# A change to a kernel

A Trainium2 kernel in raw Bass. Each change is traced through the code before it is run; then its result is given, and at the end why.

## The inputs

From the reference program:

~~~python
D_MODEL = 1024
BATCH = 1
SEQ = 512
DEPTH = 1
DEC_BATCH = 8
DEC_SEQ = 4
PAST_LEN = 4096
PAGE_SIZE = 128
HEAD_DIM = 64
Q_BLOCK = 128
NSA_HEADS = 8
NSA_KV_GROUPS = 2
NSA_HPG = NSA_HEADS // NSA_KV_GROUPS
CMP_LEN = 32
CMP_STRIDE = 16
CMP_HIDDEN = 2 * HEAD_DIM
SLC_LEN = 64
SLC_TOPN = 16
SLC_Q_BLOCK = 64
NSA_WIN = 512
FORCE_BONUS = 1.0e4
RWKV_HEADS = 8
RWKV_W = RWKV_HEADS * HEAD_DIM
R_DECAY = 64
R_ICLR = 64
R_GATE = 128
SHIFT_W = 3 * RWKV_W + R_DECAY + R_ICLR + R_GATE
GN_EPS = 64e-5
DIL_CONFIGS = ((128, 1), (512, 4), (2048, 16))
DIL_HPG = 4
DIL_HEADS = DIL_HPG * len(DIL_CONFIGS)
DIL_W = DIL_HEADS * HEAD_DIM
FF_HIDDEN = -(-8 * D_MODEL // (3 * 256)) * 256
NSA_Q = NSA_HEADS * HEAD_DIM
NSA_KV = 2 * NSA_KV_GROUPS * HEAD_DIM
NSA_GATE = 3 * NSA_HEADS
IN_SPLITS = (NSA_Q, NSA_KV, NSA_KV, NSA_KV, NSA_GATE, SHIFT_W, DIL_W, DIL_W, DIL_W, 3 * D_MODEL)
IN_W = sum(IN_SPLITS)
DEEPNORM_ALPHA = (2 * DEPTH) ** 0.25
DEEPNORM_BETA = (8 * DEPTH) ** -0.25
~~~

The reference program's inputs, by name, type and shape:

~~~text
x_prompt: float32 [1, 512, 1024]
x_sample: float32 [8, 4, 1024]
cache_nsa_cmp: float32 [1, 320, 2, 2, 128, 64]
cache_nsa_slc: float32 [1, 320, 2, 2, 128, 64]
cache_nsa_win: float32 [1, 8, 2, 2, 512, 64]
state_rwkv: float32 [1, 8, 8, 64, 64]
state_rwkv_shift: float32 [1, 8, 1, 1792]
cache_dil0: float32 [1, 8, 2, 4, 128, 64]
cache_dil1: float32 [1, 8, 2, 4, 512, 64]
cache_dil2: float32 [1, 8, 2, 4, 2048, 64]
page_table: int32 [8, 32]
c_prompt: float32 [1, 1024]
c_sample: float32 [8, 1024]
w_ada: float32 [1, 1024, 6144]
b_ada: float32 [1, 6144]
w_in: float32 [1, 1024, 8472]
phi_w1: float32 [1, 2, 32, 64, 128]
phi_pe: float32 [1, 2, 32, 64]
phi_w2: float32 [1, 2, 128, 64]
rw_mu: float32 [1, 1792]
rw_w0: float32 [1, 512]
rw_w2: float32 [1, 64, 512]
rw_a0: float32 [1, 512]
rw_a2: float32 [1, 64, 512]
rw_g2: float32 [1, 128, 512]
rw_kk: float32 [1, 512]
rw_ka: float32 [1, 512]
rw_rk: float32 [1, 8, 64]
rw_gn_g: float32 [1, 512]
rw_gn_b: float32 [1, 512]
w_br_a: float32 [1, 512, 1024]
w_br_b: float32 [1, 512, 1024]
w_br_c: float32 [1, 256, 1024]
w_o: float32 [1, 1024, 1024]
ln1_g: float32 [1, 1024]
ln1_b: float32 [1, 1024]
ln2_g: float32 [1, 1024]
ln2_b: float32 [1, 1024]
w_ffn1: float32 [1, 1024, 5632]
w_ffn2: float32 [1, 2816, 1024]
~~~

## The kernel

This version passes the check below. Parts that the changes do not touch are left out, as marked.

~~~python
import math
from contextlib import ExitStack
import numpy as np
import concourse.bass as bass
from concourse import mybir
P = 128
D = 1024
KD = D // P
SEQ = 512
DB, DT = 8, 4
NS = DB * DT
NT = SEQ + NS
# ... lines 13 to 19 left out
SHIFT_W = 1792
# ... lines 21 to 25 left out
DIL = ((128, 1), (512, 4), (2048, 16))
# ... lines 27 to 32 left out
I32 = mybir.dt.int32
# ... lines 34 to 41 left out
TILE0 = {}
TILES = {}
GROUPS = []
_t = 0
for _n, _c, _w in SEGMENTS:
    TILE0[_n], TILES[_n] = _t, -(-_w // P)
    for _o in range(0, _w, 512):
        GROUPS.append((_c + _o, min(512, _w - _o), _t + _o // P))
    _t += -(-_w // P)
NTILE = _t
TM_TILES = [TILE0["kvc"] + i for i in range(6)] + [TILE0["kc"] + i for i in range(12)]
# ... lines 53 to 67 left out
        self.eng, self.sem, self.n = eng, sem, 0
# ... lines 69 to 82 left out
def sb_maker(nc, ctx, phase):
    return lambda name, shape, dt=F32: ctx.enter_context(nc.sbuf_tensor(f"{phase}_{name}", shape, dt))
def ps_maker(nc, ctx, phase):
    return lambda name, shape: ctx.enter_context(nc.psum_tensor(f"{phase}_{name}", shape, F32))
def conditioning(nc, a, m):
    with ExitStack() as ctx:
        sem, sb, ps = (f(nc, ctx, "ada") for f in (sem_maker, sb_maker, ps_maker))
        xtok = sb("xtok", [P, 5, D])
        hT = sb("hT", [P, KD, NT])
        xT = sb("xT", [P, KD, NT])
        c9 = sb("c9", [1 + DB, D])
        prow = sb("prow", [NPROW, P])
        wada = sb("wada", [P, KD, ADA_W])
        mm = sb("mm", [P, 512])
        cT = m["cT"]
        psx = ps("psx", [P, 2, 512])
# ... lines 99 to 105 stand in the diff
        vch, modulated, high = sem("vch"), sem("modulated"), sem("high")
        with nc.Block() as block:
            @block.sync
            def _(sp):
                sp.dma_start(c9[0:1, :], a["c_prompt"]).then_inc(loaded, 16)
                sp.dma_start(c9[1:1 + DB, :], a["c_sample"]).then_inc(loaded, 16)
                sp.dma_start(m["ident"][:, :], a["c_ident"]).then_inc(loaded, 16)
                for k in range(KD):
                    sp.dma_start(wada[:, k, :], a["w_ada"][0, k * P:(k + 1) * P, 0:ADA_W]).then_inc(w_in[k], 16)
# ... lines 115 to 120 stand in the diff
                        v = v.rearrange("h d -> (h d)")
# ... lines 122 to 134 stand in the diff
                for k in range(KD):
                    i = pe.transpose(psc[:, P + k * 9:P + k * 9 + 9], c9[:, k * P:(k + 1) * P], m["ident"][0:9, 0:9])
                i.then_inc(cps, 1)
                def turn(k):
                    if k >= 2:
                        pe.wait_ge(xev, k - 1)
                    for t in range(4):
                        i = pe.transpose(psx[:, k % 2, t * P:(t + 1) * P], xtok[:, t, k * P:(k + 1) * P], m["ident"][:, :])
                    i.then_inc(xps, 1)
                for k in range(KD):
                    if k == 4:
                        pe.wait_ge(xloaded, 32)
                        for j in range(KD):
                            i = pe.transpose(psd[:, j, :], xtok[0:NS, 4, j * P:(j + 1) * P], m["ident"][0:NS, 0:NS])
# ... lines 149 to 154 left out
                    pe.wait_ge(w_in[k], 16)
                    modulation_step(pe, psm[:, 0, :], cT, wada[:, k, :], k).then_inc(mps, 1)
                pe.wait_ge(cev, 1)
                pe.wait_ge(ploaded, 16 * (len(PROWS) + 1))
# ... lines 159 to 162 left out
            def _(dve):
                chain = Chain(dve, vch)
                chain(dve.memset(cT[:, :, :], 0.0))
                dve.wait_ge(cps, 1)
                dve.tensor_copy(cT[:, :, 0:1 + DB], psc[:, P:P + 72].rearrange("p (k c) -> p k c", k=KD)).then_inc(cev, 1)
                dve.wait_ge(cps, 2)
                chain(dve.tensor_copy(xT[:, :, SEQ:NT], psd[:, :, :]))
# ... lines 170 to 175 stand in the diff
                chain(dve.tensor_copy(m["prm"][:, :], psc[:, 0:NPROW]))
# ... lines 177 to 189 stand in the diff
    return i
def modulation_turn(pe, out, rows, ident):
    for i in range(4):
        t = pe.transpose(out[:, i * P:(i + 1) * P], rows[:, i * P:(i + 1) * P], ident[:, :])
    return t
def modulation_rows(dve, m, turned, t0):
    for j in range(4):
        r = dve.tensor_tensor(m["modT"][:, t0 + 4 * j:t0 + 4 * j + 4, :],
                              turned.rearrange("p (i j c) -> p j i c", i=4, j=4)[:, j, :, 0:1 + DB],
# ... lines 199 to 209 stand in the diff
    chain(dve.tensor_tensor(os, os, modT[:, shift:shift + KD, 1:9].unsqueeze(3).to_broadcast([P, KD, DB, DT]), ALU.add))
def split_high(eng, hi, x):
    return eng.tensor_copy(hi, x)
def split_low(eng, lo, x, hi):
    return eng.tensor_tensor(lo, x, hi.bitcast(F32), ALU.subtract)
def split_product(pe, out, w, x, first, last):
    parts = ((w[0], x[0]), (w[0], x[1]), (w[1], x[0]))
    for n, (l, r) in enumerate(parts):
        for h in range(2):
            i = pe.matmul(out[:, h, 0:HN], l, r[:, h * HN:(h + 1) * HN], start=(first and n == 0), stop=(last and n == 2))
    return i
def weave(*programs):
    heads = [[next(p), i, p] for i, p in enumerate(programs)]
    while heads:
        first = min(heads, key=lambda x: (x[0], x[1]))
        try:
            first[0] = next(first[2])
        except StopIteration:
            heads.remove(first)
def split_half(pe, out, w, x, first, last):
# ... lines 230 to 235 stand in the diff
    UNSTORED = ("kvc", "vc")
# ... lines 237 to 244 stand in the diff
        self.turns = sorted(self.token + self.shift + self.gates)
        self.stored_tiles = [n for n in range(len(self.tiles)) if n not in of("kvc") + of("vc")]
        self.w = sb("w", [P, self.NW, KD, P])
        self.wh, self.wl = sb("wh", [P, 2, KD, P], F32R), sb("wl", [P, 2, KD, P], F32R)
        self.o = sb("o", [P, 3, NT])
        self.tok = sb("tok", [P, 2, 5, P])
        self.pbs = sb("pbs", [NS + 1, 2, P])
# ... lines 252 to 258 stand in the diff
        self.tstored = [sem(f"ts{i}") for i in range(2)]
        self.sstored = [sem(f"ss{i}") for i in range(2)]
        self.gstored = sem("gs")
        self.ch = sem("ch")
    def at(self, n, k=0.0):
        return n - 14 if n < 14 else (n - 14 + k / KD) * PACE
# ... lines 265 to 267 left out
        return sum(2 if i in self.token or i in self.gates else 1 for i in self.turns if i < n)
    def sync(self, sp):
        a = self.a
# ... lines 271 to 282 stand in the diff
                load(n + self.NW)
            yield self.at(n, KD + 1)
            if n in self.stored_tiles:
# ... lines 286 to 290 left out
    def emit(self, sp, n):
        a, t = self.a, self.tiles[n][1]
        if n in self.token:
            i, c = self.token.index(n), TM_TILES.index(t) * P
            sp.wait_ge(self.kept, self.turn_mark(n) + 2)
# ... lines 296 to 300 left out
        else:
            f = self.shift.index(n)
            sp.wait_ge(self.kept, self.turn_mark(n) + 1)
# ... lines 304 to 306 left out
    def finish(self, sp):
        for s in range(3):
            sp.wait_ge(self.stored[s], 16 * len([n for n in self.stored_tiles if n % 3 == s]))
        for s in range(2):
            sp.wait_ge(self.tstored[s], 32 * (len(self.token) // 2))
            sp.wait_ge(self.sstored[s], 32 * (len(self.shift) // 2))
        sp.wait_ge(self.gstored, 16)
    def tensor(self, pe):
        ident, acc, o = self.m["ident"], self.acc, self.o
        def turn_prompt(n):
            rows = self.tiles[n][2]
            pe.wait_ge(self.evac, 2 * n + 2)
            if self.turn_mark(n):
                pe.wait_ge(self.kept, self.turn_mark(n))
# ... lines 321 to 323 left out
        def turn_sample(n):
            rows = self.tiles[n][2]
            pe.wait_ge(self.kept, self.turn_mark(n) + 1)
            pe.transpose(self.tb[0:NS, 0:rows], o[0:rows, n % 3, SEQ:NT], ident[0:rows, 0:rows]).then_inc(self.turned, 1)
        def turn_shift(n):
            pe.wait_ge(self.evac, 2 * n + 2)
            if self.turn_mark(n):
                pe.wait_ge(self.kept, self.turn_mark(n))
            pe.transpose(self.tb[0:NS + 1, 0:P], o[:, n % 3, SEQ - 1:NT], ident[:, :]).then_inc(self.turned, 1)
        for n, (c, t, rows) in enumerate(self.tiles):
            for k in range(KD):
                yield self.at(n, k)
                if k == 0:
                    pe.wait_ge(self.low, n + 1)
                for h in range(2):
                    if k == 0 and n:
                        pe.wait_ge(self.evac, 2 * n - 1 + h)
                    i = split_half(pe, acc[0:rows, h, 0:HN], (self.wh[:, n % 2, k, 0:rows], self.wl[:, n % 2, k, 0:rows]),
                                   (self.m["hh"][:, k, h * HN:(h + 1) * HN], self.m["hl"][:, k, h * HN:(h + 1) * HN]), k == 0, k == KD - 1)
# ... lines 343 to 352 left out
    def scalar(self, act):
        nc, m = self.nc, self.m
        def cast(n):
            rows = self.tiles[n][2]
            act.wait_ge(self.loaded[n % self.NW], 16 * (n // self.NW + 1))
            if n >= 2:
                act.wait_ge(self.done, 2 * (n - 1))
            nc.scalar.activation(self.wh[:, n % 2, :, 0:rows], self.w[:, n % self.NW, :, 0:rows], ACT.Copy).then_inc(self.high, 1)
        def keep_prompt(n):
# ... lines 362 to 374 left out
            x.then_inc(self.kept, 1)
        def keep_sample(n):
            act.wait_ge(self.turned, self.turn_mark(n) + 2)
            if n in self.token:
                i = self.token.index(n)
                nc.scalar.activation(self.tok[0:NS, i % 2, 4, :], self.tb[0:NS, 0:P], ACT.Copy).then_inc(self.kept, 1)
            else:
                nc.scalar.activation(self.gate[0:NS, 4, :], self.tb[0:NS, 0:24], ACT.Sigmoid).then_inc(self.kept, 1)
                act.sem_inc(self.sig, 1)
                act.wait_ge(self.kept, self.turn_mark(n) + 2)
# ... lines 385 to 387 left out
        for n, (c, t, rows) in enumerate(self.tiles):
# ... lines 389 to 400 left out
            for h in range(2):
                act.wait_ge(self.done, 2 * n + 1 + h)
                nc.scalar.activation(self.o[0:rows, n % 3, h * HN:(h + 1) * HN], self.acc[0:rows, h, 0:HN], ACT.Copy).then_inc(self.evac, 1)
    def vector(self, dve):
        for n, (c, t, rows) in enumerate(self.tiles):
            yield self.at(n - 1, -0.4) if n else self.at(0) - 0.9
            dve.wait_ge(self.high, n + 1)
            split_low(dve, self.wl[:, n % 2, :, 0:rows], self.w[:, n % self.NW, :, 0:rows], self.wh[:, n % 2, :, 0:rows]).then_inc(self.low, 1)
# ... lines 409 to 422 left out
        rows = TM[SEQ + b * DT:SEQ + (b + 1) * DT]
# ... lines 424 to 439 left out
    for name, w, heads, rows, cut in (("dil2", 2048, 8, 1, 28), ("dil1", 512, 8, 4, 4), ("win", 512, 4, 4, 4), ("dil0", 128, 8, 16, 1)):
# ... lines 441 to 446 left out
def shift_caches(eng, proj, a, copied):
    pieces = cache_pieces(a)
    first, last = 15, len(proj.tiles) - 2
# ... lines 450 to 469 left out
class Mixer:
    def __init__(self, nc, a, m, ctx, proj):
        sem, sb, ps = (f(nc, ctx, "rw") for f in (sem_maker, sb_maker, ps_maker))
# ... lines 473 to 502 left out
        self.consts, self.sht, self.ch, self.free = (sem(n) for n in ("consts", "sht", "ch", "free"))
        self.pbl, self.mixed, self.squashed, self.lora, self.lorad, self.squares, self.summed, self.rooted = (
            sem(n) for n in ("pbl", "mixed", "squashed", "lora", "lorad", "squares", "summed", "rooted"))
        self.bonused, self.bsum, self.cumd, self.exps, self.final, self.turned, self.tkept = (
            sem(n) for n in ("bonused", "bsum", "cumd", "exps", "final", "turned", "tkept"))
# ... lines 508 to 510 left out
        self.s0, self.x1, self.x1k, self.osp, self.ok, self.u, self.uk, self.sd, self.sk, self.od, self.oadd, self.cch = (
            sem(n) for n in ("s0", "x1", "x1k", "osp", "ok", "u", "uk", "sd", "sk", "od", "oadd", "cch"))
        self.mean, self.cen, self.var, self.std, self.gated, self.normed, self.nch, self.back, self.fin, self.fink = (
            sem(n) for n in ("mean", "cen", "var", "std", "gated", "normed", "nch", "back", "fin", "fink"))
    at = staticmethod(lambda h: (slice((h % 2) * 64, (h % 2) * 64 + 64), h // 2))
# ... lines 516 to 530 left out
    def sync(self, sp):
# ... lines 532 to 539 left out
        pt = a["PT"][TILE0["pb"] * P:TILE0["pb"] * P + SHIFT_W, :].rearrange("(n p) t -> p n t", p=P)
# ... lines 541 to 749 left out
        pos, at = self.pos, self.at
# ... lines 751 to 849 left out
        pos, at, C, S = self.pos, self.at, self.C, self.S
# ... lines 851 to 901 left out
    def state_scalar(self, act):
        c = Chain(act, self.sach)
        nc, C = self.nc, self.C
        for n in range(NCH):
# ... lines 906 to 910 left out
            nc.scalar.activation(self.U[cb, :], C[cb, 0], ACT.Copy, scale=-1.0).then_inc(self.uk, 1)
            act.wait_ge(self.osp, n + 1)
            nc.scalar.activation(self.m["obT"][:, :, n * CH:(n + 1) * CH], C[:, 1, 0:4 * CH].rearrange("p (f c) -> p f c", f=4),
                                 ACT.Copy).then_inc(self.ok, 1)
# ... lines 915 to 919 left out
    def state_vector(self, dve):
# ... lines 921 to 924 left out
        for c in range(NCH):
# ... lines 926 to 934 left out
            dve.tensor_tensor(S[:, :, :], S[:, :, :], self.gam[:, t % 2, :, c % 2:c % 2 + 1].to_broadcast([P, 4, HD]), ALU.mult).then_inc(self.sk, 1)
            yield self.c_at(c, 4.2)
            dve.wait_ge(self.od, c + 1)
            oc = self.m["obT"][:, :, c * CH:(c + 1) * CH]
            dve.tensor_tensor(oc, oc, f4(C[:, 1]), ALU.add).then_inc(self.oadd, 1)
    ORDER = (1, 2, 3, 4, 0)
# ... lines 941 to 1012 left out
class SampleRecurrence:
    HR = HD // 2
    HH = HR // 2
    def __init__(self, nc, a, m, ot, sem, sb):
# ... lines 1017 to 1024 left out
        self.loaded, self.ch, self.done, self.back = (sem(s) for s in ("sloaded", "sch", "sdone", "sback"))
    def load(self, sp):
        st, HR = self.a["state_rwkv"][0].rearrange("b h i j -> (b h) i j"), self.HR
        for ih in range(2):
            sp.dma_start(self.S[ih * 64:ih * 64 + 64], st[:, ih * HR:(ih + 1) * HR, :]).then_inc(self.loaded, 16)
            for b in range(DB):
                p0 = ih * 64 + b * 8
                rows = self.a["DQ"][b * DT:(b + 1) * DT]
                for t in range(DT):
                    sp.dma_start(self.q[t][p0:p0 + 8], rows[t, 0:5].rearrange("q (h d) -> h q d", h=8)).then_inc(self.loaded, 16)
                sp.dma_start(self.vs[p0:p0 + 8], rows[:, 5, :].rearrange("t (h d) -> h t d", h=8)[:, :, ih * HR:(ih + 1) * HR]).then_inc(self.loaded, 16)
    def vector(self, dve, start, pace):
# ... lines 1037 to 1040 left out
        for t in range(DT):
            r, d, k, kk, b = (self.q[t][:, j, :] for j in range(5))
            for i in range(2):
# ... lines 1044 to 1047 left out
                if t == 0 and i == 0:
                    dve.wait_ge(self.loaded, 16 * (2 + 2 * DB * (DT + 1)))
# ... lines 1050 to 1078 left out
def project_and_mix(nc, a, m):
    with ExitStack() as ctx:
        sem, sb = (f(nc, ctx, "rws") for f in (sem_maker, sb_maker))
        proj = Projection(nc, a, m, ctx)
# ... lines 1083 to 1103 left out
class Compression:
# ... lines 1105 to 1107 left out
    def __init__(self, nc, a, m, ctx):
        sem, sb, ps = (f(nc, ctx, "cmp") for f in (sem_maker, sb_maker, ps_maker))
# ... lines 1110 to 1112 left out
        self.rows = lambda h: P if h < 2 else SEQ // 16
# ... lines 1114 to 1116 left out
            self.mark.append(n)
            n += 2 * self.nhalf(s)
        self.w1h, self.w1l = sb("w1h", [P, 2, 16, P], F32R), sb("w1l", [P, 2, 16, P], F32R)
        self.w2 = sb("w2", [P, 2, HD])
# ... lines 1121 to 1132 stand in the diff
        second = second.rearrange("p (r h n) -> p r h n", r=2, h=2)
        self.R = lambda w: first[:, (w % 6 + 2) % 4] if w % 6 < 4 else second[:, w % 6 - 4]
        self.Rp = m["oaT"][:, :, :].rearrange("p k t -> p (k t)")[:, 0:2048].rearrange("p (i n) -> p i n", i=2)
        self.RTh, self.RTl = sb("RTh", [P, 2, 8, self.NX + 1], F32R), sb("RTl", [P, 2, 8, self.NX + 1], F32R)
        self.hrow = self.dbias[:, :, :].rearrange("p g n -> p (g n)")[0:1, 0:2 * P]
# ... lines 1138 to 1154 stand in the diff
        sp.dma_start(self.w1[:, 1], w1[:, 1]).then_inc(self.w1in[1], 16)
        sp.dma_start(self.w2[:, :, :], a["phi_w2"][0].rearrange("v h d -> h v d")).then_inc(self.loaded, 16)
    def read(self, w):
        return self.mark[w] + 2 * self.nhalf(self.work[w][0])
# ... lines 1159 to 1165 stand in the diff
            elif w == 4:
                pool.wait_ge(self.wfree, 2)
                pool.wait_ge(self.hcr, 1)
# ... lines 1169 to 1175 stand in the diff
                    pool.wait_ge(self.turned, self.read(w - 2))
                col = TM_COL["cmp"] + c * HD
                pool.dma_start(self.Rp[0:32, c % 2, :].rearrange("c (l d) -> c l d", l=16),
                               a["TM"][0:SEQ, col:col + HD].rearrange("(c l) d -> c l d", l=16)).then_inc(self.gotp[c % 2], 16)
        pool.wait_ge(self.turned, self.read(DB * 4 - 5))
        t = TILE0["qa"] * P
        qA, kvA = (self.first[:, i].rearrange("p h n -> p (h n)") for i in range(2))
# ... lines 1183 to 1185 left out
        for i, (name, col) in enumerate((("kvs", "slc"), ("kvw", "win"))):
            t = TILE0[name] * P
# ... lines 1188 to 1192 left out
        dist = self.first[:, 2:4].rearrange("p i h n -> p (i h n)")
# ... lines 1194 to 1197 left out
    def tensor(self, pe):
        m, pT, pH, pK, hid, w2 = self.m, self.pT, self.pH, self.pK, self.hid, self.w2
        def turn(w):
# ... lines 1201 to 1203 left out
            for h in range(self.nhalf(s)):
# ... lines 1205 to 1208 left out
                for kq in range(2):
                    if k >= 4:
                        pe.wait_ge(self.kept, k - 3)
# ... lines 1212 to 1216 left out
        def hidden(w):
            s, c = self.work[w]
            pe.wait_ge(self.kept, self.read(w))
# ... lines 1220 to 1228 left out
            i.then_inc(self.hd, 1)
        def project(w):
# ... lines 1231 to 1233 left out
            if w >= 2:
                pe.wait_ge(self.ok, w - 1)
# ... lines 1236 to 1242 left out
            i.then_inc(self.od, 1)
# ... lines 1244 to 1246 left out
        pe.wait_ge(self.loaded, 32)
        pe.transpose(pK[:, 0, 256:288], self.per[:, :], m["ident"][0:32, 0:32]).then_inc(self.pet, 1)
        for w in range(len(self.work)):
# ... lines 1250 to 1252 left out
            if w == 0:
                yield 0.15
                pe.wait_ge(self.pek, 1)
# ... lines 1256 to 1259 left out
                i.then_inc(self.hcr, 1)
            yield w + 0.2
            if w in (0, 2):
                pe.wait_ge(self.wfree, w // 2 + 1)
            hidden(w)
            if w == 0:
                yield 0.87
                pe.wait_ge(self.hcs, 1)
                for v in range(2):
                    i = pe.transpose(pK[:, 0, 300 + v:301 + v], self.hrow[:, v * P:(v + 1) * P], m["ident"][0:1, 0:1])
                i.then_inc(self.hcd, 1)
# ... lines 1271 to 1281 left out
    def scalar(self, act):
        nc = self.nc
        def high(w):
            if w >= 2:
                act.wait_ge(self.hd, w - 1)
            for k, at, x in self.keep_at(w):
                act.wait_ge(self.turned, k + 1)
                nc.scalar.activation(self.RTh[at], x, ACT.Copy).then_inc(self.high, 1)
        yield -0.9
        high(0)
        for w, (s, c) in enumerate(self.work):
            if w + 1 < len(self.work):
                yield w + 0.1
                high(w + 1)
            yield w + 0.85
            act.wait_ge(self.hd, w + 1)
            if w >= 2:
                act.wait_ge(self.od, w - 1)
            if w == 0:
                act.wait_ge(self.hck, 1)
            nc.scalar.activation(self.hid[:, w % 2, 0:self.nwin(s)], self.pH[:, w % 2, 0:self.nwin(s)], ACT.Gelu_apprx_tanh,
                                 bias=self.hc[:, c // 2:c // 2 + 1]).then_inc(self.act, 1)
        yield len(self.work) + 1
        act.wait_ge(self.m["pat_q"], 32)
        qA = self.first[:, 0].rearrange("p h n -> p (h n)").rearrange("p (n t) -> p n t", n=HPG)
        for h, slope in enumerate(slopes(GRP * HPG)):
# ... lines 1308 to 1323 stand in the diff
            ch(dve.tensor_copy(x[:, :, :, self.NX], self.zero[:, :].rearrange("p (s k) -> p s k", s=2)))
        def weights(v):
            dve.wait_ge(self.w1in[v], 16)
            ch(split_high(dve, self.w1h[:, v], self.w1[:, v]))
            split_low(dve, self.w1l[:, v], self.w1[:, v], self.w1h[:, v]).then_inc(self.wfree, 1)
        def low(k, at, x):
            dve.wait_ge(self.high, k + 1)
            split_low(dve, self.RTl[at], x, self.RTh[at]).then_inc(self.kept, 1)
        def result(w):
# ... lines 1333 to 1335 left out
            dve.wait_ge(self.od, w + 1)
            nw = self.nwin(s)
            if v == 0:
# ... lines 1339 to 1341 left out
                dve.tensor_copy(m["kcT"][gp, s, 0:NC_S], pK[gp, w % 2, 0:NC_S]).then_inc(self.ok, 1)
            else:
# ... lines 1344 to 1347 left out
                i.then_inc(self.ok, 1)
# ... lines 1349 to 1351 left out
        for x in self.keep_at(0):
            low(*x)
        yield -0.45
        dve.wait_ge(self.pet, 1)
        dve.tensor_copy(self.peT[:, :], self.pK[:, 0, 256:288]).then_inc(self.pek, 1)
        for w in range(len(self.work)):
            if w + 1 < len(self.work):
                for j, x in enumerate(self.keep_at(w + 1)):
                    yield w + 0.12 + 0.1 * j
                    low(*x)
            if w == 0:
                yield 0.6
                dve.wait_ge(self.hcr, 1)
                dve.tensor_copy(self.hrow, self.pK[0:1, 0, 0:2 * P]).then_inc(self.hcs, 1)
                weights(1)
                yield 0.88
                dve.wait_ge(self.hcd, 1)
                dve.tensor_copy(self.hc[:, :], self.pK[:, 0, 300:302]).then_inc(self.hck, 1)
# ... lines 1370 to 1374 left out
class Dilated:
# ... lines 1376 to 1378 left out
    def __init__(self, nc, a, m, ctx, cmp):
        sem, sb = (f(nc, ctx, "sdi") for f in (sem_maker, sb_maker))
# ... lines 1381 to 1387 left out
        self.bias = sb("bias", [P, 3, DT, 36])
# ... lines 1389 to 1395 left out
        (self.fl, self.qtr, self.qk, self.qd, self.loaded, self.sx, self.ex, self.ch, self.fin, self.ft, self.used, self.jch, self.qsp, self.zeroed,
         self.low, self.turned, self.least, self.top, self.wx, self.parts, self.whole) = (
            sem(n) for n in ("fl", "qtr", "qk", "qd", "loaded", "sx", "ex", "ch", "fin", "ft", "used", "jch", "qsp", "zeroed",
# ... lines 1399 to 1401 left out
        self.order = part(0, 0) + part(1, 0) + part(0, 1) + part(2, 0) + part(1, 1) + part(2, 1)
    def arrived(self, i):
        return 16 * 16 * (i // self.NB + 1)
    def load(self, eng, i):
        g, v, p = self.order[i]
        cache, done, buf = self.a[f"cache_dil{g}"][0], self.here[i % self.NB], self.kv[:, i % self.NB]
        for h in range(4):
            for s in range(4):
                dst = buf[NS * h + s:NS * (h + 1):4]
                if g == 0:
                    src = cache[:, v, h].rearrange("b (s j) d -> b s (j d)", s=4)[:, s]
                elif g == 1:
                    src = cache[:, v, h].rearrange("b (s c n) d -> b s c (n d)", s=4, c=4)[:, s, p]
                else:
                    src = cache[:, v, h].rearrange("b (s c i r) d -> b s c i (r d)", s=4, c=4, i=8)[:, s, p, :, 0:DT * HD]
                    dst = dst.rearrange("p (i n) -> p i n", i=8)
                eng.dma_start(dst, src).then_inc(done, 16)
    def sync(self, sp):
# ... lines 1420 to 1422 left out
        sp.dma_start(self.bias[:, :, :, :], a["c_dbias"]).then_inc(self.loaded, 16)
# ... lines 1424 to 1426 left out
        for g in range(3):
            for v in range(2):
                c = TM_COL["kc" if v == 0 else "vc"] + 256 * g
                for h in range(4):
                    sp.dma_start(self.new[NS * h:NS * (h + 1):4, g, v], a["TM"][SEQ:NT, c + h * HD:c + (h + 1) * HD].rearrange("(b i) d -> b i d", i=DT)
                                 ).then_inc(self.loaded, 16)
# ... lines 1433 to 1445 left out
    def tensor(self, pe):
# ... lines 1447 to 1462 left out
        pe.wait_ge(cmp.ok, u)
        pe.wait_ge(self.low, 1)
        pe.transpose(self.side(u)[0:DT, :], self.st[:, 1, 0, :], m["ident"][:, :]).then_inc(self.turned, 1)
        yield u + 2.15
        pe.wait_ge(cmp.ok, u + 1)
# ... lines 1468 to 1472 left out
        pe.wait_ge(cmp.ok, u + 3)
# ... lines 1474 to 1479 left out
        pe.wait_ge(cmp.ok, len(cmp.work))
# ... lines 1481 to 1494 left out
    def vector(self, dve):
# ... lines 1496 to 1500 left out
        dve.tensor_copy(self.pick.rearrange("p t (b s) -> p t b s", s=4),
                        m["ident"][0:NS, 0:NS].rearrange("p (b t) -> p t b", t=DT).unsqueeze(3).to_broadcast([NS, DT, DB, 4])).then_inc(self.qk, 1)
# ... lines 1503 to 1520 left out
        at = [1.6]
# ... lines 1522 to 1626 left out
    at = 0
# ... lines 1628 to 1631 left out
def trunk(nc, a, m):
    BR = (("w_br_b", "obT", 4, 1), ("w_br_a", "oaT", 4, 0), ("w_br_c", "ocT", 2, 2))
    NB = 10
    NF = FF // P
# ... lines 1636 to 1642 left out
    with ExitStack() as ctx:
        sem, sb, ps = (f(nc, ctx, "trk") for f in (sem_maker, sb_maker, ps_maker))
# ... lines 1645 to 1655 left out
        hh, hl = sb("hh", [P, KD, NT], F32R), sb("hl", [P, KD, NT], F32R)
        wh2, wl2 = sb("wh2", [P, KD * P], F32R), sb("wl2", [P, KD * P], F32R)
        sb("pad", [P, 128])
# ... lines 1659 to 1675 left out
        mean, var, rstd, shift = (lambda e, j=j: stat(e)[:, 12 + j:13 + j] for j in range(4))
# ... lines 1677 to 1680 left out
        prm, modT, ident = m["prm"], m["modT"], m["ident"]
        loaded = [sem(f"w{i}") for i in range(3)]
        gl = [[sem(f"g{i}{b}") for b in range(3)] for i in range(2)]
        w0high, w0low, summed, gated, mhigh = (sem(x) for x in ("w0high", "w0low", "summed", "gated", "mhigh"))
        xhigh, xlow, whigh, wlow, ohigh, olow, sig, adone, used, merged, gput, gkept, ch, ach = (sem(s) for s in (
# ... lines 1686 to 1749 left out
        turned = pz[:, 4:6, :].rearrange("p b (k t) -> p (b k) t", k=4)
        turned_s = pz[:, 7, 0:KD * NS].rearrange("p (k t) -> p k t", k=KD)
        with nc.Block() as block:
            @block.sync
            def _(sp):
                def load(r):
                    kind, i = raw[r]
                    s = slot(r)
                    before = [j for j in range(1, r) if slot(j) == s]
                    if before:
                        taken(sp, before[-1])
                    if kind == "A":
                        branch_weights(sp, a, w[:, s, :], i, loaded[s])
                        return
                    if kind == "O":
                        src, dst = a["w_o"][0][i * P:(i + 1) * P, :], w[:, s, 0:D]
                    elif i < N1:
                        t, u = i // 2, i % 2
                        src = w1r[:, :, u * FF + t * P:u * FF + (t + 1) * P]
                        dst = w[:, s, 0:KD * P].rearrange("p (k n) -> p k n", k=KD)
                    else:
                        c, p = (i - N1) // (NF // 2), (i - N1) % (NF // 2)
                        src = w2r[:, 2 * p:2 * p + 2, c * 512:(c + 1) * 512]
                        dst = w[:, s, 0:D].rearrange("p (k n) -> p k n", k=2)
                    sp.dma_start(dst, src).then_inc(loaded[s], 16)
# ... lines 1775 to 1844 left out
            def _(pe):
# ... lines 1846 to 1969 left out
                for i in range(N1, LAST):
                    pe.wait_ge(wsplit, i + 1)
                    first = (i - N1) % (NF // 2) == 0
# ... lines 1973 to 2119 left out
            def _(dve):
# ... lines 2121 to 2159 left out
                scale, shifts = modT[:, 4 * KD:5 * KD, :], modT[:, 3 * KD:4 * KD, :]
# ... lines 2161 to 2310 left out
def prompt_attention(nc, a, m):
# ... lines 2312 to 2318 left out
    NU = len(units)
    NW = 3 * NU
# ... lines 2321 to 2325 left out
    with ExitStack() as ctx:
        sem, sb, ps = (f(nc, ctx, "pat") for f in (sem_maker, sb_maker, ps_maker))
# ... lines 2328 to 2349 left out
        loadedC, qs, sc, added, topped, ex, weighed, scaled, tr, ka, kd, pv, okept, ch = (
# ... lines 2351 to 2407 left out
        with nc.Block() as block:
# ... lines 2409 to 2493 left out
            def _(act):
                def exps(w):
# ... lines 2496 to 2498 left out
                    for hh in range(2):
                        bias = st[:, u % 4, 0, b, hh:hh + 1] if kind == "A" else tot[:, u % 4, 0, hh:hh + 1]
# ... lines 2501 to 2579 left out
                            c(dve.tensor_scalar(m["modT"][:, 4 * KD:5 * KD, :], m["modT"][:, 4 * KD:5 * KD, :], 1.0, None, ALU.add))
# ... lines 2581 to 2630 left out
def first_keys(pool, a, m):
    src = a["cache_nsa_slc"][0].rearrange("n v g (c l) d -> (n v g c) (l d)", l=16)
    for g in range(GRP):
        pool.indirect_dma_start(out=m["keys0"][:, g * 1024:(g + 1) * 1024], out_offset=None, in_=src,
                                in_offset=bass.IndirectOffsetOnAxis(ap=m["idx"][:, g, 0:1], axis=0)).then_inc(m["got_keys0"], 16)
# ... lines 2636 to 2639 left out
class SampleAttention:
# ... lines 2641 to 2643 left out
        sem, sb, ps = (f(nc, ctx, "sna") for f in (sem_maker, sb_maker, ps_maker))
# ... lines 2645 to 2716 left out
    def pool(self, pool):
        a, idx = self.a, self.m["idx"]
# ... lines 2719 to 2721 left out
        for i, (x, b, h) in enumerate(self.pieces):
# ... lines 2723 to 2740 left out
            for g in range(GRP):
                pool.indirect_dma_start(out=self.slot((x, b, h))[:, g * 1024:(g + 1) * 1024], out_offset=None, in_=src,
                                        in_offset=bass.IndirectOffsetOnAxis(ap=idx[:, g + (2 if x == "V" else 0), 2 * b + h:2 * b + h + 1], axis=0),
# ... lines 2744 to 2922 left out
    def scalar(self, act):
        nc = self.nc
        for x in self.steps:
            if x[0] in ("WK", "K", "X") and self.by_act(x) and x[0] != "X":
                dst, src = self.keep(act, x)
                nc.scalar.activation(dst, src, ACT.Copy).then_inc(self.eva, 1)
            elif x[0] == "C1":
                for g in range(2):
                    act.wait_ge(self.cx, g + 1)
                    nc.scalar.activation(self.sc_[:, g, :], self.sc_[:, g, :], ACT.Exp, bias=self.st[:, g, 0:1], accum_out=self.st[:, g, 1:2]).then_inc(self.ce, 1)
            elif x[0] == "NS":
                for g in range(2):
                    act.wait_ge(self.wx, g + 1)
                    nc.scalar.activation(self.sw[:, g, :], self.sw[:, g, :], ACT.Exp, bias=self.st[:, g, 2:3], accum_out=self.st[:, g, 3:4]).then_inc(self.we, 1)
            elif x[0] == "X":
# ... lines 2938 to 2942 left out
                nc.scalar.activation(self.s[:, g, r], self.s[:, g, r], ACT.Exp, bias=self.st[:, g, 5:6], accum_out=self.sum[:, g, c:c + 1]).then_inc(self.ex, 1)
                if self.by_act(x):
                    dst, src = self.keep(act, x)
                    nc.scalar.activation(dst, src, ACT.Copy).then_inc(self.eva, 1)
            elif x[0] == "F":
                act.wait_ge(self.ft, x[1] + 1)
                self.place_out(lambda dst, src: nc.scalar.activation(dst, src, ACT.Copy), x[1], 1).then_inc(self.a1, 1)
# ... lines 2950 to 3080 left out
def sample_attention(nc, a, m):
    with ExitStack() as ctx:
        sna = SampleAttention(nc, a, m, ctx)
        with nc.Block() as block:
# ... lines 3085 to 3094 left out
            @block.scalar
            def _(act):
                sna.scalar(act)
            @block.vector
# ... lines 3099 to 3111 stand in the diff
            "cT": sb("cT", [P, KD, 32]),
            "modT": sb("modT", [P, MODT, 1 + DB]),
        }
        for name in ("copied", "shift_rows_out", "token_rows_out", "sample_state_out", "prompt_state_out", "y_out0", "w0_in"):
            m[name] = ctx.enter_context(nc.semaphore(name))
        with ExitStack() as mixer:
            m["obT"] = mixer.enter_context(nc.sbuf_tensor("obT", [P, 4, NT], F32))
# ... lines 3119 to 3124 stand in the diff
                m[name] = mixer.enter_context(nc.sbuf_tensor(name, [P, chunks, NT], F32))
            with ExitStack() as nsa:
                m["hT"] = nsa.enter_context(nc.sbuf_tensor("hT", [P, KD, NT], F32))
                m["kcT"] = nsa.enter_context(nc.sbuf_tensor("kcT", [P, DB + 1, 256], F32))
                m["vc"] = nsa.enter_context(nc.sbuf_tensor("vc", [P, DB + 1, 2, P], F32))
                m["idx"] = nsa.enter_context(nc.sbuf_tensor("idx", [P, 4, 2 * DB], I32))
                m["pat_q"], m["pat_in"] = (nsa.enter_context(nc.semaphore(n)) for n in ("pat_q", "pat_in"))
                for phase in NSA[:1]:
                    phase(nc, a, m)
                for name, shape in (("ringA", [P, 4, 2048]), ("qd", [P, HPG, NS]), ("qx", [P, HPG, NS]), ("gd", [P, 2, 3]), ("cbias", [P, NC_S]), ("same", [P, P]),
                                    ("forced", [P, NBLK]), ("ctab", [P, 8]), ("nb", [P, 2, 2, NS]), ("ovl", [P, 2, NBLK]),
                                    ("KN", [P, 2, NS]), ("VN", [NS, 2, P])):
                    m[name] = nsa.enter_context(nc.sbuf_tensor(name, shape, F32))
                m["sna_in"] = nsa.enter_context(nc.semaphore("sna_in"))
                m["got_keys0"] = nsa.enter_context(nc.semaphore("got_keys0"))
                m["win_in"] = [nsa.enter_context(nc.semaphore(f"win_in{v}")) for v in range(2)]
# ... lines 3141 to 3152 left out
def constants():
# ... lines 3154 to 3161 left out
    c["lane"] = (np.arange(P, dtype=np.int32) % 8).reshape(P, 1)
    rel = np.arange(P)[:, None] - np.arange(SEQ)[None, :] + SEQ - P
    ok = [rel >= 0] + [(rel >= 0) & (rel <= w) & (rel % d == 0) for w, d in DIL]
    c["dist"] = np.stack([np.where(o, rel, BIG) for o in ok]).astype(np.float32)
# ... lines 3166 to 3181 left out
    for g in range(2):
        ok = (b[None, :] == 4 * g + r[:, None] // 32) & (n[None, :] <= q[:, None])
        nb[:, 0, g] = np.where(ok, -slope[:, None] * (q[:, None] - n[None, :]), -BIG)
# ... lines 3185 to 3189 left out
    bias = []
    for g, (_, d) in enumerate(DIL):
        rel = np.where(old, 128 + t - i, t - n) if g == 0 else np.where(old, d * (128 - i), 0)
        ok = np.where(old, (i >= t) | (g > 0), (s == 0) & ((n <= t) if g == 0 else (n == t)))
# ... lines 3194 to 3230 left out
~~~

## The check

Each version is built for the chip and then run in the instruction-level simulator with its race detector on. The run must end, and the outputs must be finite and agree with the reference within bounds. A version can fail by a data race, a semaphore race, a deadlock, NaN or inf, wrong values, a read of memory that it has not written, or a refusal by the build. The simulator fills memory that was never written with NaN and refuses most reads of bytes that still belong to an earlier tile.

## Change 1, to the kernel above

~~~diff
--- before.py
+++ after.py
@@ -99,7 +99,7 @@
         psd = ps("psd", [P, KD, NS])
         psc = ps("psc", [P, 512])
         psm = ps("psm", [P, 2, 512])
-        loaded, xloaded, ploaded = sem("loaded"), sem("xloaded"), sem("ploaded")
+        loaded, xloaded, ploaded, paged = (sem(n) for n in ("loaded", "xloaded", "ploaded", "paged"))
         w_in = [sem(f"w{i}") for i in range(KD)]
         silu = sem("silu")
         xps, xev, cps, cev, mps, mev = (sem(s) for s in ("xps", "xev", "cps", "cev", "mps", "mev"))
@@ -115,6 +115,8 @@
                     if k == 3:
                         sp.dma_start(xtok[:, 0:4, :], a["x_prompt"][0].rearrange("(t p) d -> p t d", p=P)).then_inc(xloaded, 16)
                         sp.dma_start(xtok[0:NS, 4, :], a["x_sample"].rearrange("b t d -> (b t) d")).then_inc(xloaded, 16)
+                sp.dma_start(m["pt"][:, :], a["page_lanes"]).then_inc(paged, 16)
+                sp.dma_start(m["lane"][:, :], a["c_lane"]).then_inc(paged, 16)
                 for name, rows in PROWS:
                     v = a[name][0]
                     if name == "rw_rk":
@@ -122,13 +124,23 @@
                     sp.dma_start(prow[PROW[name]:PROW[name] + rows, :],
                                  v.rearrange("(r c) -> r c", c=P)).then_inc(ploaded, 16)
                 sp.dma_start(m["headones"][:, :], a["c_headones"]).then_inc(ploaded, 16)
+                w_r = a["w_in"][0].rearrange("(k p) n -> p k n", p=P)
+                sp.wait_ge(xps, KD)
+                for n, (c, t, rows) in enumerate(input_tiles(Projection.ORDER)[0:Projection.NW]):
+                    sp.dma_start(xtok[:, n, :].rearrange("p (k c) -> p k c", k=KD)[:, :, 0:rows], w_r[:, :, c:c + rows]).then_inc(m["w_in"][n], 16)
             @block.scalar
             def _(act):
                 act.wait_ge(loaded, 48)
                 nc.scalar.activation(c9[:, :], c9[:, :], ACT.Silu).then_inc(silu, 1)
+                act.wait_ge(xev, KD)
                 act.wait_ge(modulated, 1)
                 for k in range(KD):
-                    nc.scalar.activation(m["hh"][:, k], hT[:, k], ACT.Copy).then_inc(high, 1)
+                    scale, shift = m["modT"][:, KD + k, 0:1], m["modT"][:, k, 0:1]
+                    if k >= BY_ACT:
+                        nc.scalar.activation(hT[:, k, 0:SEQ], xT[:, k, 0:SEQ], ACT.Identity, bias=shift, scale=scale)
+                    nc.scalar.activation(m["hh"][:, k, 0:SEQ], xT[:, k, 0:SEQ], ACT.Identity, bias=shift, scale=scale).then_inc(high, 1)
+                act.wait_ge(modulated, 2)
+                nc.scalar.activation(m["hh"][:, :, SEQ:NT], hT[:, :, SEQ:NT], ACT.Copy).then_inc(high, 1)
             @block.tensor
             def _(pe):
                 pe.wait_ge(silu, 1)
@@ -170,6 +182,11 @@
                 for k in range(KD):
                     dve.wait_ge(xps, k + 1)
                     dve.tensor_copy(xT[:, k, 0:SEQ], psx[:, k % 2, :]).then_inc(xev, 1)
+                dve.wait_ge(paged, 32)
+                chain(dve.tensor_scalar(m["pt"][:, :], m["pt"][:, :], 32.0, None, ALU.mult))
+                chain(dve.tensor_tensor(m["pt"][:, :], m["pt"][:, :], m["lane"][:, 0:1].to_broadcast([P, 2 * DB]), ALU.add))
+                for c in range(4):
+                    chain(dve.tensor_scalar(m["pages"][:, c, :], m["pt"][:, :], float(8 * c), None, ALU.add))
                 dve.wait_ge(mps, KD)
                 dve.tensor_copy(mm[:, :], psm[:, 0, :]).then_inc(mev, 1)
                 dve.wait_ge(cps, 3)
@@ -177,13 +194,19 @@
                 dve.wait_ge(mps, KD + 1)
                 chain(modulation_rows(dve, m, psm[:, 1, :], 0))
                 chain(dve.tensor_scalar(m["modT"][:, KD:2 * KD, :], m["modT"][:, KD:2 * KD, :], 1.0, None, ALU.add))
+                dve.sem_inc(modulated, 1)
                 dve.wait_ge(xev, KD)
-                modulate(dve, chain, hT, xT, m["modT"], 0, KD)
+                modulate_samples(dve, chain, hT, xT, m["modT"], 0, KD)
                 dve.sem_inc(modulated, 1)
                 for k in range(KD):
+                    if k < BY_ACT:
+                        chain(dve.tensor_scalar(hT[:, k, 0:SEQ], xT[:, k, 0:SEQ], m["modT"][:, KD + k, 0:1], m["modT"][:, k, 0:1], ALU.mult, ALU.add))
                     dve.wait_ge(high, k + 1)
-                    split_low(dve, m["hl"][:, k], hT[:, k], m["hh"][:, k]).then_inc(vch, 1)
+                    split_low(dve, m["hl"][:, k, 0:SEQ], hT[:, k, 0:SEQ], m["hh"][:, k, 0:SEQ])
+                dve.wait_ge(high, KD + 1)
+                split_low(dve, m["hl"][:, :, SEQ:NT], hT[:, :, SEQ:NT], m["hh"][:, :, SEQ:NT])
 ADA_W = 2048
+BY_ACT = 5
 def modulation_step(pe, out, cT, w, k):
     for j in range(4):
         i = pe.matmul(out[32 * j:32 * j + 32, :], cT[:, k, :], w[:, 512 * j:512 * j + 512], start=(k == 0), stop=(k == KD - 1))
@@ -199,11 +222,7 @@
                               m["prm"][:, PROW["b_ada"] + t0 + 4 * j:PROW["b_ada"] + t0 + 4 * j + 4]
                               .unsqueeze(2).to_broadcast([P, 4, 1 + DB]), ALU.add)
     return r
-def modulate(dve, chain, out, x, modT, shift, scale):
-    for k in range(KD):
-        dve.tensor_scalar(out[:, k, 0:SEQ], x[:, k, 0:SEQ], modT[:, scale + k, 0:1], modT[:, shift + k, 0:1],
-                          ALU.mult, ALU.add).then_inc(chain.sem, 1)
-        chain.n += 1
+def modulate_samples(dve, chain, out, x, modT, shift, scale):
     xs = x[:, :, SEQ:NT].rearrange("p k (b t) -> p k b t", t=DT)
     os = out[:, :, SEQ:NT].rearrange("p k (b t) -> p k b t", t=DT)
     chain(dve.tensor_tensor(os, xs, modT[:, scale:scale + KD, 1:9].unsqueeze(3).to_broadcast([P, KD, DB, DT]), ALU.mult))
@@ -230,6 +249,9 @@
     for n, (l, r) in enumerate(((w[0], x[0]), (w[0], x[1]), (w[1], x[0]))):
         i = pe.matmul(out, l, r, start=(first and n == 0), stop=(last and n == 2))
     return i
+def input_tiles(order):
+    groups = [g for n in order for g in GROUPS if TILE0[n] <= g[2] < TILE0[n] + TILES[n]]
+    return [(c + j * P, t0 + j, min(P, w - j * P)) for c, w, t0 in groups for j in range(-(-w // P))]
 class Projection:
     NW = 3
     ORDER = ("pb", "kvc", "kvs", "kvw", "kc", "vc", "ga", "qa", "qc", "gm")
@@ -237,8 +259,7 @@
     def __init__(self, nc, a, m, ctx):
         sem, sb, ps = (f(nc, ctx, "inp") for f in (sem_maker, sb_maker, ps_maker))
         self.nc, self.a, self.m = nc, a, m
-        groups = [g for n in self.ORDER for g in GROUPS if TILE0[n] <= g[2] < TILE0[n] + TILES[n]]
-        self.tiles = [(c + j * P, t0 + j, min(P, w - j * P)) for c, w, t0 in groups for j in range(-(-w // P))]
+        self.tiles = input_tiles(self.ORDER)
         of = lambda name: [n for n, x in enumerate(self.tiles) if 0 <= x[1] - TILE0[name] < TILES[name]]
         self.shift, self.gates = of("pb"), of("ga")
         self.token = [n for n, x in enumerate(self.tiles) if x[1] in TM_TILES]
@@ -252,7 +273,7 @@
         self.gate = sb("gate", [P, 5, 24])
         self.acc = ps("acc", [P, 2, 512])
         self.tb = ps("tb", [P, 512])
-        self.loaded = [sem(f"w{i}") for i in range(self.NW)]
+        self.loaded = m["w_in"]
         self.high, self.low, self.done, self.evac, self.turned, self.kept, self.sig = (
             sem(s) for s in ("high", "low", "done", "evac", "turned", "kept", "sig"))
         self.stored = [sem(f"st{i}") for i in range(3)]
@@ -271,12 +292,8 @@
         w_r = a["w_in"][0].rearrange("(k p) n -> p k n", p=P)
         def load(n):
             c, t, rows = self.tiles[n]
-            if n >= self.NW:
-                sp.wait_ge(self.low, n - self.NW + 1)
+            sp.wait_ge(self.low, n - self.NW + 1)
             sp.dma_start(self.w[:, n % self.NW, :, 0:rows], w_r[:, :, c:c + rows]).then_inc(self.loaded[n % self.NW], 16)
-        yield self.at(0) - 2
-        for n in range(self.NW):
-            load(n)
         for n, (c, t, rows) in enumerate(self.tiles):
             if n + self.NW < len(self.tiles):
                 yield self.at(n, -3)
@@ -1121,12 +1138,10 @@
         self.per = sb("per", [32, P])
         self.peT = sb("peT", [P, 32])
         self.hc = sb("hc", [P, 2])
-        self.pt = sb("pt", [P, 2 * DB], I32)
-        self.lane = sb("lane", [P, 1], I32)
         self.zero = sb("zero", [P, 16])
         self.hid = sb("hid", [P, 2, self.NX])
         self.dbias = sb("dbias", [P, 3, 129])
-        sb("pad", [P, 8])
+        sb("pad", [P, 32])
         m["R"] = self.first = first = sb("R", [P, 4, 2, 1024])
         second = m["hT"][:, :, :].rearrange("p k t -> p (k t)")[:, 0:4096]
         self.w1 = second.rearrange("p (v c h) -> p v c h", v=2, c=16)
@@ -1138,17 +1153,15 @@
         self.pT = ps("pT", [P, 4, 512])
         self.pH = ps("pH", [P, 2, 512])
         self.pK = ps("pK", [P, 2, 512])
-        (self.wfree, self.loaded, self.idx, self.ix, self.pet, self.pek, self.hcd, self.hck, self.turned, self.high,
+        (self.wfree, self.loaded, self.ix, self.pet, self.pek, self.hcd, self.hck, self.turned, self.high,
          self.kept, self.hd, self.act, self.od, self.ok) = (sem(s) for s in (
-             "wfree", "loaded", "idx", "ix", "pet", "pek", "hcd", "hck", "turned", "high", "kept", "hd", "act", "od", "ok"))
-        self.pages, self.hcr, self.hcs = sem("pages"), sem("hcr"), sem("hcs")
+             "wfree", "loaded", "ix", "pet", "pek", "hcd", "hck", "turned", "high", "kept", "hd", "act", "od", "ok"))
+        self.hcr, self.hcs = sem("hcr"), sem("hcs")
         self.w1in = [sem(f"w1in{v}") for v in range(2)]
         self.got = [sem(f"got{i}") for i in range(self.NR)]
         self.gotp = [sem(f"gotp{i}") for i in range(2)]
     def sync(self, sp):
         a = self.a
-        sp.dma_start(self.pt[:, :], a["page_lanes"]).then_inc(self.pages, 16)
-        sp.dma_start(self.lane[:, :], a["c_lane"]).then_inc(self.pages, 16)
         w1 = a["phi_w1"][0].rearrange("v l d h -> v (l d) h").rearrange("v (c p) h -> p v c h", p=P)
         sp.dma_start(self.w1[:, 0], w1[:, 0]).then_inc(self.w1in[0], 16)
         sp.dma_start(self.per[:, :], a["phi_pe"][0].rearrange("v l d -> (v l d)").rearrange("(c p) -> c p", p=P)).then_inc(self.loaded, 16)
@@ -1159,7 +1172,6 @@
     def pool(self, pool):
         a = self.a
         src = a["cache_nsa_cmp"][0].rearrange("n v g (c l) d -> (n v g c) (l d)", l=16)
-        pool.wait_ge(self.idx, 5)
         for w, (s, c) in enumerate(self.work):
             if w >= self.NR:
                 pool.wait_ge(self.turned, self.read(w - self.NR))
@@ -1169,7 +1181,7 @@
             for h in range(2):
                 pool.indirect_dma_start(
                     out=self.R(w)[:, h, :], out_offset=None, in_=src,
-                    in_offset=bass.IndirectOffsetOnAxis(ap=self.m["idx"][:, c, 2 * s + h:2 * s + h + 1], axis=0),
+                    in_offset=bass.IndirectOffsetOnAxis(ap=self.m["pages"][:, c, 2 * s + h:2 * s + h + 1], axis=0),
                 ).then_inc(self.got[w % self.NR], 16)
             if s == DB - 1:
                 if c >= 2:
@@ -1308,16 +1320,11 @@
             x = qA[h // HPG * HD:(h // HPG + 1) * HD, h % HPG, :]
             nc.scalar.activation(x, x, ACT.Copy, scale=-HD ** -0.5 / slope)
     def vector(self, dve):
-        m, pt = self.m, self.pt
+        m = self.m
         ch = Chain(dve, self.ix)
         yield -3
-        dve.wait_ge(self.pages, 32)
-        ch(dve.tensor_scalar(pt[:, :], pt[:, :], 32.0, None, ALU.mult))
-        ch(dve.tensor_tensor(pt[:, :], pt[:, :], self.lane[:, 0:1].to_broadcast([P, 2 * DB]), ALU.add))
         for c in range(4):
-            dve.tensor_scalar(m["idx"][:, c, :], pt[:, :], float(8 * c), None, ALU.add).then_inc(self.idx, 1)
-        dve.wait_ge(self.idx, 4)
-        dve.sem_inc(self.idx, 1)
+            ch(dve.tensor_scalar(m["idx"][:, c, :], m["pages"][:, c, :], 0.0, None, ALU.add))
         ch(dve.memset(self.zero[:, :], 0.0))
         for x in (self.RTh, self.RTl):
             ch(dve.tensor_copy(x[:, :, :, 256], self.zero[:, :].rearrange("p (s k) -> p s k", s=2)))
@@ -3099,13 +3106,17 @@
             def _(dve):
                 sna.vector(dve)
 W0_AT = 224128
-KEYS_AT = 215808
+KEYS_AT = 215936
+PAGES_AT = 228512
 def build(nc, a):
     with ExitStack() as ctx:
         def sb(name, shape, dt=F32):
             return ctx.enter_context(nc.sbuf_tensor(name, shape, dt))
         m = {
             "w0": nc.alloc_sbuf_tensor_at("w0", [P, 10 * P], F32, offset=W0_AT),
+            "pt": nc.alloc_sbuf_tensor_at("pt", [P, 2 * DB], I32, offset=PAGES_AT),
+            "lane": nc.alloc_sbuf_tensor_at("lane", [P, 1], I32, offset=PAGES_AT + 64),
+            "pages": nc.alloc_sbuf_tensor_at("pages", [P, 4, 2 * DB], I32, offset=PAGES_AT + 96),
             "keys0": nc.alloc_sbuf_tensor_at("keys0", [P, 2048], F32, offset=KEYS_AT),
             "ident": sb("ident", [P, P]), "headones": sb("headones", [P, P]),
             "prm": sb("prm", [P, NPROW]), "gateP": sb("gateP", [P, 4, 24]),
@@ -3119,6 +3130,7 @@
             with ExitStack() as first:
                 for name in ("hh", "hl"):
                     m[name] = first.enter_context(nc.sbuf_tensor(name, [P, KD, NT], F32R))
+                m["w_in"] = [first.enter_context(nc.semaphore(f"w_in{i}")) for i in range(Projection.NW)]
                 for phase in FIRST:
                     phase(nc, a, m)
             for name, chunks in (("oaT", 4), ("ocT", 2)):
~~~

### Trace

1. The diff, hunk by hunk.
- Conditioning semaphores: `paged` is added.
- Sync, first part: `m["pt"]` and `m["lane"]` are loaded, each adding 16 to `paged`.
- Sync, tail: after `xps` reaches KD, three `w_in` tiles go into `xtok[:, 0..2]`, raising `m["w_in"][n]`.
- Scalar: `hh` prompt columns come from `xT` by Identity with pointer scale and bias. For k>=5 `hT` is written too. Sample columns are one copy.
- Vector: `pages` is computed; `modulated` is raised twice; `hT` for k<5 and all `hl` are written here.
- `modulate` becomes `modulate_samples`; `input_tiles` is factored out.
- Projection: `loaded = m["w_in"]`; the first three loads are gone.
- Compression: `pt`, `lane` and the semaphores `idx`, `pages` go; `pad` is 8 -> 32 floats. Gathers index `m["pages"]`; `m["idx"]` is a copy.
- Build: `KEYS_AT` +128, three tensors fixed near `PAGES_AT`, `w_in` semaphores made before the FIRST phases.

2. Do the prefetched weights land where `self.w` is later read? In conditioning the first SBUF tensor is `xtok` [P,5,1024]. In `project_and_mix`, `Projection(...)` follows only the makers, and its first `sb` call is `self.w` [P,3,8,128]. Both stand on the stack right after `hh` and `hl`. Slot n is 1024 floats, 4096 bytes, in each; the view `"p (k c) -> p k c"` gives k a step of 128 floats, the same as `w[:, n, k, :]`. Tiles 0, 1, 2 of `input_tiles(Projection.ORDER)` are the same list as `self.tiles`. The bytes match.

3. Are the old contents of `xtok` still wanted? `turn(k)` transposes from `xtok[:, t, ...]`, t = 0..3, and its last transpose raises `xps`. At `sp.wait_ge(xps, KD)` turn(7) is done, and the Trainium skill's TensorE page says matmuls complete in program order, so all 32 transposes have read. Slot 4, read for `psd`, is not overwritten (slots 0..2 only). The x load itself was waited for through `xloaded` before those turns. No hazard remains.

4. The DMAs may still be in flight when the block ends. The reader is `cast(n)`: `act.wait_ge(self.loaded[n % self.NW], 16 * (n // self.NW + 1))`, so n=0 waits for 16, raised by the conditioning DMA; n=3 waits for 32, raised by `load(3)`. The semaphores are created in `first`, outside both phases, so the count carries over. No other tensor takes the three slots, since `self.w` is exactly 12288 bytes. `split_low` for tile 0 waits `high` 1, behind that cast.

5. The removed guard `if n >= self.NW`: `load` is now called only as `load(n + self.NW)`. First trip: load(3) waits `low` 1; then load(4) waits 2; the last, load(L-1), waits L-3. Each `low` comes after the DVE read of that slot, which itself follows the ACT read. No negative wait arises.

6. SP order against deadlock: `prow` and `headones` loads are issued before the wait on `xps`. PE's turns need `xloaded`, `w_in[k]` and `xev`, all served by earlier SP or DVE instructions. DVE's wait on `paged` 32 sits after the eight `xev` copies, and its two DMAs were issued without a wait. The two share a semaphore but only the full total is waited for. ACT waits `xev` 8, then `modulated` 1, which DVE raises before it waits on `high`. No cycle.

7. The modulation. DVE: `modulation_rows(..., 0)` fills modT tiles 0..15, the chained +1 goes on tiles 8..15, then `sem_inc(modulated, 1)`. The use in the kernel (an uncounted series followed by a chained instruction) fits a chain that increments and waits; its body is left out. ACT reads `modT[:, 8 + k, 0:1]` and `modT[:, k, 0:1]` after 1, and `xT` prompt columns after `xev` 8. [P,1] pointer scale and bias are legal on ScalarE.

8. DVE k=0: `hT` is written and chained, `high` 1 awaited, `hl` = `hT` - `hh`. k=4 is the last made by DVE. k=5: ACT writes `hT[:, 5]` without an increment, then `hh[:, 5]` with `high` 6. Can DVE see 6 while the `hT` write is unfinished? The PSUM page of the Trainium skill calls ScalarE's queue strict FIFO and fires an attached update on completion. The skill does not say in so many words that completion of an ACT instruction implies its predecessor's. The passing kernel leans on such order on DVE: four `modulation_rows` instructions with only the last chained. This is the thinnest ordering in the change, though the same strict FIFO description covers both engines.

9. Does `hh` from ACT match `hT` from DVE for k<5? ACT rounds a fused result, DVE multiplies and adds. `hl` is the difference to the actual `hh`, so `hh + hl` restores `hT` to within the low part's precision. Values hold.

10. Samples: `modulate_samples` chains both operations on columns 512..543, raises `modulated` to 2, ACT copies all k and raises `high` to 9. DVE waits KD + 1 = 9. ACT's `hT` prompt writes are disjoint columns. The last `split_low` calls have no increment; formerly they raised `vch`, but nothing printed waited for those counts, so the phase edge was already the ordering used.

11. Page indices: `pt`*32 + lane + 8c, chained at each step, same arithmetic and dtype as the old code. `pages` is [P,4,16], and the gather takes `[:, c, 2 * s + h]`, h up to 1, s up to 7: column 15 is in range. The removed `pool.wait_ge(self.idx, 5)` guarded in-phase writes; the table is now finished two phases before, the last write chained. `m["idx"]` = pages + 0.0 is chained in Compression; its printed readers are `first_keys` and the sample attention, whose phases come later.

12. Fixed addresses in bytes. `pt` 228512..228576, `lane` 228576..228580, `pages` 228608..228864: no overlap among them. `w0` is 224128 + 5120 = 229248, so all three lie inside `w0`. Keys: 215936 + 8192 = 224128, ending exactly where `w0` starts. Is `w0` loaded while `pages` is live? The load is in left-out lines; copying `pages` to `idx` for later phases fits a load after Compression. Whether the mixer or Dilated tensors reach 228512 cannot be summed from the printed lines. Conditioning itself sums to about 175 KB.

13. Compression's `R` must keep its address, since prompt attention takes over data in it. Removed: `pt` 64 bytes and `lane` 4, 32 if tensors are aligned to 32 bytes. Added: 24 floats, 96. With 32-byte slots the shift is zero, which the new layout's +64 and +96 also reflects.

14. Names: uses of `modulate`, `cmp.idx` or `cmp.pt` in left-out lines cannot be checked; no printed line still uses them. Semaphores: FIRST gains three besides conditioning's own `paged`, and Projection gives up three; Compression gives up two.

15. Weighing: no printed line gives a fault. The riskiest new access is the weight DMA into `xtok` under another phase's name, closed by `sp.wait_ge(xps, KD)` and by the `loaded` wait in `cast`. The remaining risks are the `pages` bytes inside `w0` and ACT's unsignalled `hT` write. The forecast is that the version passes.

Verdict before the run: it passes the check (chance of passing: 81 in 100).

### Result

The version read memory that it had not written, or went out of bounds.

~~~text
RuntimeError: Attempt to read data for sbuf tensor inp_w (id: 27) accessed memory that's potentially conflicting with
  - ada_xtok (line 84, 
~~~

## Trying a fix

The message names tensor `inp_w`, id 27, as the one read, and `ada_xtok`, tied to line 84, as the conflicting one; it is cut after that line number. Conditioning writes the first three weight tiles through `xtok[:, n, :]`. `Projection` then allocates `self.w` on the same bytes, and `cast(0)` reads `self.w[:, 0]` once `m["w_in"][0]` reaches 16. The addresses and counts match, but no write through `inp_w` has taken those bytes over, so they still belong to `ada_xtok`. The new `xtok` DMA, with the first loads removed from `Projection.sync`, set this off. A repair that keeps the prefetch can use one tensor, alive over both phases, that is written and read. Allocating it in `first` after `hh` and `hl` keeps the prefetch and `self.w`'s place. The wait on `xps` then guards nothing and goes.

~~~diff
--- before.py
+++ after.py
@@ -126,7 +126,6 @@
                 sp.dma_start(m["headones"][:, :], a["c_headones"]).then_inc(ploaded, 16)
                 w_r = a["w_in"][0].rearrange("(k p) n -> p k n", p=P)
-                sp.wait_ge(xps, KD)
                 for n, (c, t, rows) in enumerate(input_tiles(Projection.ORDER)[0:Projection.NW]):
-                    sp.dma_start(xtok[:, n, :].rearrange("p (k c) -> p k c", k=KD)[:, :, 0:rows], w_r[:, :, c:c + rows]).then_inc(m["w_in"][n], 16)
+                    sp.dma_start(m["w_first"][:, n, :, 0:rows], w_r[:, :, c:c + rows]).then_inc(m["w_in"][n], 16)
             @block.scalar
             def _(act):
@@ -266,5 +265,5 @@
         self.turns = sorted(self.token + self.shift + self.gates)
         self.stored_tiles = [n for n in range(len(self.tiles)) if n not in of("kvc") + of("vc")]
-        self.w = sb("w", [P, self.NW, KD, P])
+        self.w = m["w_first"]
         self.wh, self.wl = sb("wh", [P, 2, KD, P], F32R), sb("wl", [P, 2, KD, P], F32R)
         self.o = sb("o", [P, 3, NT])
@@ -3131,4 +3130,5 @@
                 for name in ("hh", "hl"):
                     m[name] = first.enter_context(nc.sbuf_tensor(name, [P, KD, NT], F32R))
+                m["w_first"] = first.enter_context(nc.sbuf_tensor("w_first", [P, Projection.NW, KD, P], F32))
                 m["w_in"] = [first.enter_context(nc.semaphore(f"w_in{i}")) for i in range(Projection.NW)]
                 for phase in FIRST:
~~~

The DMA and `cast` now use one tensor, so the ownership refusal should end, and no earlier tile lies under it. Conditioning grows by 12288 bytes, from about 175 KB to about 188 KB, below `KEYS_AT`; the projection phase keeps its total and addresses. The semaphore counts stay as they were. What remains is a fault that the first may have hidden: the bytes of `pages` inside `w0`. A pass is likelier than not. Chance of passing: 83 in 100.

The patched version passed the check.

The pass confirms that one tensor, written by the prefetch and read by `cast`, ends the refusal, and that it hid no second fault that the check finds; it was not run on a chip. The patch cures the ownership fault and keeps the prefetch. It gives up 12288 bytes per partition through conditioning. Dropping `sp.wait_ge(xps, KD)` follows from leaving `xtok`, but no run tested that line alone. The printed code shows no second place to mend.

## Why change 1 failed

The deciding rule is the check's own: most reads of bytes that still belong to an earlier tile are refused. Before the change, the first three loads went through `self.w` itself, so each slot had been written under the name by which `cast` reads it.

Likely only the checker objects. Slot n has the same 4096-byte extent and layout in both tensors, the last transposes are waited for, and `cast` waits for each slot's full 16, which the Trainium skill's DMA page equates with all data landed. The failing version on a chip: not run.

The trace in hindsight. Step 2 went wrong in its conclusion. Its "The bytes match" is true of addresses and layout, but it took that as enough. Step 4 repeated this with "No other tensor takes the three slots", although `ada_xtok` and `inp_w` are themselves two tensors. Step 15 picked the right access as riskiest but closed it with `xps` and `loaded`, which order time and say nothing of ownership; its "no printed line gives a fault" was false.

The diff and the printed kernel together showed the fault before the run. `self.w` was still made by its own `sb` call in a line that the diff leaves alone, the loop `for n in range(self.NW):` with its loads was deleted, and the check states its ownership rule.

Step 8's unsignalled ACT write of `hT` and step 12's `pages` inside the range of `w0` both remain in the patched version. Neither made its check fail, which settles nothing about a chip. For `pages`, the conditioning writes and the gathers' reads use one name, unlike the weights.

To carry over. When a load is moved into an earlier phase, check that it writes the same allocation that the later phase reads, and that nothing else writes its bytes from the load to the last read. Matching addresses and semaphore counts do not satisfy a checker that tracks which tensor owns the bytes.
